# A change to a kernel

A Trainium2 kernel in raw Bass. Each change is traced through the code before it is run; then its result is given, and at the end why.

## The inputs

From the reference program:

~~~python
D_MODEL = 1024
BATCH = 1
SEQ = 256
DEPTH = 1
CHUNK = 64
MEM_LEN = 256
CONV_DIM = D_MODEL
CONV_WIDTH = 3
SB_HEADS = 16
SB_HEAD_DIM = 64
SB_DIM = SB_HEADS * SB_HEAD_DIM
SB_BLOCK = 128
X_HEADS = 4
X_HEAD_DIM = 256
X_DIM = X_HEADS * X_HEAD_DIM
N_BRANCH = 3
D_FF = 4 * D_MODEL
EPS = 1e-6
IN_SPLITS = [CONV_DIM, CONV_DIM, CONV_DIM, SB_DIM, SB_DIM, SB_DIM, X_DIM, N_BRANCH * D_MODEL]
IN_COLS = int(sum(IN_SPLITS))
DEPTH_2 = 2
FOX_HEADS = 8
FOX_HEAD_DIM = 64
FOX_WIDTH = FOX_HEADS * FOX_HEAD_DIM
RET_HEADS = 4
RET_HEAD_DIM = 128
RET_WIDTH = RET_HEADS * RET_HEAD_DIM
MIX_WIDTH = FOX_WIDTH + RET_WIDTH
IN_COLS_2 = 3 * FOX_WIDTH + FOX_HEADS + 4 * RET_WIDTH
D_FF_2 = 4 * D_MODEL
Q_BLOCK = 128
RET_CHUNK = 128
ROPE_BASE = 10000.0
LN_EPS = 1e-5
GN_EPS = 1e-5
DEEPNORM_ALPHA = (2 * DEPTH_2) ** 0.25
DEEPNORM_BETA = (8 * DEPTH_2) ** -0.25
_drawn_inputs = setup_inputs
def setup_inputs(seed=0):
    out = dict(first_inputs(seed))
    for name, value in second_inputs(seed + 1).items():
        if name != "x":
            out[name + "_2"] = value
    return out
def setup_inputs(seed=0):
    import zlib
    import numpy as np
    out = dict(_drawn_inputs(seed))
    spreads = {}
    factors = {'g_mix': 2.689,
     'g_mem': 8.0,
     'q_norm_g': 8.0,
     'k_norm_g': 8.0,
     'g_mlp': 3.034,
     'ret_gn_g_2': 8.0}
    for name, (base, spread) in spreads.items():
        noise = np.random.default_rng([zlib.crc32(name.encode()), seed]).standard_normal(out[name].shape)
        drawn = base * np.exp(spread * noise) if base else spread * noise
        out[name] = __import__('jax').numpy.asarray(drawn.astype(out[name].dtype))
    for name, factor in factors.items():
        out[name] = (out[name] * factor).astype(out[name].dtype)
    return out
~~~

## The kernel

This version passes the check below. Parts that the changes do not touch are left out, as marked.

~~~python
import numpy as np
import concourse.bass as bass
from concourse import mybir
from contextlib import ExitStack
F32 = mybir.dt.float32
F32R = mybir.dt.float32r
ALU = mybir.AluOpType
ACT = mybir.ActivationFunctionType
AX = mybir.AxisListType
P = 128
D = 1024
T = 256
KT = D // P
# ... lines 14 to 22 left out
SB0 = 10
# ... lines 24 to 28 left out
EVACS1, EVACS2 = 60, 12
FOX_HEADS, RET_HEADS = 8, 4
SB_PAIRS, X_HEADS = 8, 4
G_MIX, G_MEM, G_Q, G_K, CONVW = 0, 8, 16, 18, 20
# ... lines 33 to 39 stand in the diff
        self.eng, self.sem, self.base, self.n = eng, sem, base, 0
    def mark(self, ins):
        ins.then_inc(self.sem, 1)
        self.n += 1
    def settle(self):
        self.eng.wait_ge(self.sem, self.base + self.n)
def build(nc, mem_t, x_t, x, w1, w2, rows1, rows2, rows3, par1, par2, con1, con2, turns, out):
    with ExitStack() as ctx:
        def sb(name, shape, dt=F32):
            return ctx.enter_context(nc.sbuf_tensor(name, shape, dt))
        def sem(name):
            return ctx.enter_context(nc.semaphore(name))
# ... lines 52 to 59 left out
        B5, B6, B7 = (sb(f"B{i}", [P, KT, T]) for i in (5, 6, 7))
        spb = sb("spb", [P, 2, 2, 384])
        soft = sb("soft", [P, 2, 384])
        staged = sb("staged", [P, 2, 512])
        sqh = sb("sqh", [P, 2, 512])
        rs = sb("rs", [P, 3, T])
        cst = sb("cst", [P, CONSTS1])
        par = sb("par", [P, PARAMS1])
# ... lines 68 to 77 stand in the diff
        u, y = B4, B5
        kx, qx = B6, B7
        vx = B4[:, :, :].rearrange("p a t -> p (a t)")[:, 0:2 * D].rearrange("p (m n) -> p m n", m=2)
        ox = B3
# ... lines 82 to 91 left out
        hid_s = spb[:, :, :, :].rearrange("p a b t -> p (a b t)")[:, 0:1024].rearrange(
# ... lines 93 to 100 left out
        rott = soft[:, :, :].rearrange("p a t -> p (a t)")[:, 0:512].rearrange("p (h d j) -> p h d j", h=4, d=2)
# ... lines 102 to 107 left out
        con = B7[:, :, :].rearrange("p a t -> p (a t)")[:, 0:CONSTS2]
        cos_b = con[:, C_COS:C_COS + 128].rearrange("p (m j) -> p m j", m=2)
        sin_b = con[:, C_SIN:C_SIN + 256].rearrange("p (m d j) -> p m d j", m=2, d=2)
        decay = con[:, C_DECAY:C_DECAY + 4 * T].rearrange("p (h n) -> p h n", h=4)
        causal = con[:, C_CAUSAL:C_CAUSAL + 384]
        gate_rows = soft[0:FOX_HEADS, 0, 0:T]
# ... lines 114 to 119 stand in the diff
        aps = ctx.enter_context(nc.psum_tensor("aps", [P, 4, 512], F32))
        raw_loaded = [sem("raw_loaded0"), sem("raw_loaded1")]
        x_piece = [sem(f"x_piece{i}") for i in range(4)]
        w_piece = [sem(f"w_piece{i}") for i in range(8)]
        names = """qk_scaled front_g front_hi front_lo vs_var vs_log vs_scale mem_loaded x_loaded par_loaded cst_loaded con_loaded lpar_loaded out_stored
            hi_ready lo_ready gemm_done evac act_step dve_step pads
            nsq nsum nvar nlog nrow nt nhi nlo resid acc_ready sqsum rows_loaded gn_row_loaded
# ... lines 127 to 133 stand in the diff
            wf_hi_ready wf_lo_ready f_mm f_gate
            f_sp f_decay f_out f_in0 f_in1 fx_s fx_l fx_max fx_e fx_p fx_t fx_pt fx_o fx_ohi fx_oe
            rt_x rt_tr rt_c rg_sig rg_t rn_s rn_m rn_o gn_v gn_log gn_r gn_n gn_y gn_tr gn_hi gn_lo""".split()
# ... lines 137 to 142 left out
        def heads_bank(n, j):
            return aps[:, j if n < 3 else 2 + j, :]
        def acc(m, cp):
            return aps[:, 2 * m + cp, :]
# ... lines 147 to 150 left out
        def turned(m, j):
            return aps[:, 2 * m + j, :]
# ... lines 153 to 164 left out
        def retention_bank(h):
            return (aps[:, 0, :], aps[:, 1, :], gps[:, 1, :], gps[:, 3, :])[h]
        def retention_out(b):
            return (aps[:, 1, :], aps[:, 0, :])[b]
        def retention_turned(m):
            return aps[:, 2 + m, :]
        def rotated(u):
            return aps[:, 3 if u == 3 else 2, :]
        def blocks(cols):
            return [cols[:, t:t + 3:2].unsqueeze(2) for t in range(2)]
# ... lines 175 to 177 left out
        def _(sp):
# ... lines 179 to 189 left out
            sp.dma_start(cst[:, :], con1).then_inc(s["cst_loaded"], 16)
# ... lines 191 to 194 left out
            sp.dma_start(B7[:, :, :], mem_t.rearrange("(k p) t -> p k t", p=P)).then_inc(s["mem_loaded"], 16)
# ... lines 196 to 200 left out
            sp.wait_ge(s["sb_z"], SB_PAIRS)
# ... lines 202 to 209 left out
            sp.dma_start(g_mlp, rows1[0:1, :].to_broadcast([P, D])).then_inc(s["rows_loaded"], 16)
# ... lines 211 to 214 left out
            for ly in range(LAYERS):
# ... lines 216 to 226 left out
                sp.dma_start(gn_row, rows3[ly:ly + 1, :].to_broadcast([P, 4 * P])).then_inc(s["gn_row_loaded"], 16)
# ... lines 228 to 253 left out
        def _(act):
# ... lines 255 to 261 left out
            def split_gates(n):
                act.wait_ge(s["lpar_loaded"], 16 * (n + 1))
                act.activation(wf_hi[:, :], lpar[:, W_F:PARAMS2], ACT.Copy).then_inc(s["wf_hi_ready"], 1)
# ... lines 265 to 268 left out
            def evac(dst, src, done, scale=1.0):
                act.wait_ge(s["gemm_done"], done)
                act.activation(dst, src, ACT.Copy, scale=scale).then_inc(s["evac"], 1)
            def rsqrt_start(v, tmp, r0, done):
                st.mark(act.activation(tmp, v, ACT.Ln))
                st.settle()
                act.activation(r0, tmp, ACT.Exp, scale=-0.5).then_inc(done, 1)
            def squares(src, sq, q0, q1, done):
                act.activation(sq[:, 2 * q0:2 * q1, 0:T], src[:, 2 * q0:2 * q1, :], ACT.Square)\
                   .then_inc(done, 1)
# ... lines 279 to 335 left out
            def up_hi(n, ub, m):
                act.wait_ge(s["up_tr"], 2 * n + m + 1)
                act.activation(Q_hi[:, 0:4, m * P:(m + 1) * P], four(up_bank(0, m)), ACT.Copy)\
# ... lines 339 to 365 left out
                    split(h0, l0 + 33)
                    split_gates(n)
            def sb_out(i):
# ... lines 369 to 387 stand in the diff
                    for a in range(2):
                        c = 2 * m + a
                        ins = act.activation(B7[:, 4 + c, :], heads[:, m, a * T:(a + 1) * T], ACT.Square,
# ... lines 391 to 395 left out
            def cx_out(h):
                act.wait_ge(s["cx_o"], h + 1)
                act.activation(ox[:, 2 * h:2 * h + 2, :], two(aps[:, 2, :]), ACT.Copy)\
                   .then_inc(s["cx_oe"], 1)
            def cx_copy(h):
# ... lines 401 to 403 left out
                act.activation(xpt, aps[:, 3, :], ACT.Copy).then_inc(s["cx_pt"], 1)
            def cx_exp(h):
# ... lines 406 to 408 left out
                for t in range(2):
                    act.activation(xp[:, t, :], aps[:, h % 2, t * T:(t + 1) * T], ACT.Exp,
                                   bias=small[:, 1, 2 * h + t:2 * h + t + 1], scale=1.0 / 16,
                                   accum_out=small[:, 2, 2 * h + t:2 * h + t + 1]).then_inc(s["cx_exp"], 1)
            act.preload_act_table_set("natural_log_exp_and_others")
            def front_piece(k):
# ... lines 415 to 417 left out
                act.activation(Q_hi[:, k, :], B6[:, k, :], ACT.Identity, scale=par[:, G_MIX + k:G_MIX + k + 1])\
                   .then_inc(s["front_g"], 1)
                act.wait_ge(w_piece[k], 16)
                act.activation(w_hi[:, k // 4, c], raw[:, k // 4, c], ACT.Copy)\
                   .then_inc(s["hi_ready" if k % 4 == 3 else "front_hi"], 1)
            def values_out(j):
                for m in range(2):
                    act.wait_ge(s["gemm_done"], 2 * j + 2)
                    act.activation(chunk(vs, m, j), bank(2 * j + m), ACT.Identity,
                                   scale=small[:, 3, 2 + m:3 + m]).then_inc(s["evac"], 1)
# ... lines 428 to 449 left out
            for h in range(SQK, FFN1):
# ... lines 451 to 454 left out
                elif h < CC:
                    i = (h - SQK) // 2
                    if h % 2 == 0:
                        evac(qs[:, 2 * i:2 * i + 2, :], two(ps), h + 1, scale=0.125)
                    else:
                        evac(ks[:, 2 * i:2 * i + 2, :], two(ps), h + 1)
                elif h < CH:
                    i = h - CC
                    evac(u[:, 2 * i:2 * i + 2, 2:T + 2], two(ps), h + 1)
                elif h < MK:
# ... lines 465 to 468 left out
                elif h < MV or XQ <= h < XQ + 4:
# ... lines 470 to 475 left out
                elif h < XQ:
# ... lines 477 to 479 left out
                elif h < WO1:
# ... lines 481 to 485 left out
                    elif (h - 36) % 4 == 3:
# ... lines 487 to 490 left out
                elif h == WO1:
                    act.preload_act_table_set("natural_log_exp_and_others")
                if h in (GATED["conv"] + 4, WO1):
                    for m in range(2):
                        j = int(h == WO1)
                        act.wait_ge(s["mg_tr"], 2 * j + m + 1)
                        act.activation(operand(Q_hi, m, j), four(turned(m, j)), ACT.Copy)\
                           .then_inc(s["mg_hi"], 1)
                if h == MEM0:
                    act.wait_ge(s["mem_loaded"], 16)
                    for a in range(2):
# ... lines 502 to 515 stand in the diff
                    rms_hi(1, h - MEM0 - 2, B5, R_hi)
                if h in heads_ends:
                    head_log(heads_ends.index(h))
                if CV0 <= h < CV0 + 4:
# ... lines 520 to 522 left out
                    act.activation(R_hi[:, 2 * i:2 * i + 2, :], y[:, 2 * i:2 * i + 2, :], ACT.Copy)\
# ... lines 524 to 533 left out
                if h == GATED["x"] - 1:
                    act.wait_ge(s["gemm_done"], h + 1)
                    act.wait_ge(s["cx_oe"], X_HEADS)
                    for i in range(4):
                        act.activation(Q_hi[:, 2 * i:2 * i + 2, :], ox[:, 2 * i:2 * i + 2, :], ACT.Copy)\
# ... lines 539 to 546 left out
            for ly in range(LAYERS):
# ... lines 548 to 550 left out
                def fox_softplus():
                    act.wait_ge(s["f_gate"], ly + 1)
                    st.mark(act.activation(gate_tmp, gate_rows, ACT.Abs))
                    st.settle()
                    st.mark(act.activation(gate_tmp, gate_tmp, ACT.Exp, scale=-1.0))
                    st.settle()
                    act.activation(gate_tmp, gate_tmp, ACT.Ln, bias=one_col[0:FOX_HEADS, :]).then_inc(s["f_sp"], 1)
                def fox_out(c):
                    act.wait_ge(s["fx_o"], ly * 4 + c + 1)
                    act.activation(Q_hi[:, c, :], gps[:, 3, 0:T], ACT.Copy).then_inc(s["fx_ohi"], 1)
                def fox_copy(c):
                    act.wait_ge(s["fx_t"], ly * 4 + c + 1)
                    act.activation(fpt, aps[:, 2:4, 0:384], ACT.Copy).then_inc(s["fx_pt"], 1)
                def fox_exp(c):
                    act.wait_ge(s["fx_max"], ly * 4 + c + 1)
                    for hh in range(2):
                        for t, (c0, c1) in enumerate(((0, 128), (128, 384))):
                            i = 4 * c + 2 * hh + t
                            act.activation(fl[:, hh, c0:c1], fl[:, hh, c0:c1], ACT.Exp,
                                           bias=small[:, 1, i:i + 1], accum_out=small[:, 2, i:i + 1])\
                               .then_inc(s["fx_e"], 1)
                act.preload_act_table_set("natural_log_exp_and_others")
                def rotated_out(r):
                    act.wait_ge(s["rt_tr"], ly * 4 + r + 1)
                    act.activation((rq if r < 2 else rk)[:, :, (r % 2) * P:(r % 2 + 1) * P],
                                   four(rotated(r)), ACT.Copy).then_inc(s["rt_c"], 1)
                for l in range(LWO):
                    ps = bank(l + 2)
                    done = h0 + (l + 1)
# ... lines 580 to 588 left out
                    elif l == LRG + 1:
                        for m in range(2):
                            act.wait_ge(s["gemm_done"], done)
# ... lines 592 to 595 left out
                    if l == LFV + 1:
                        act.wait_ge(s["f_mm"], ly + 1)
                        act.activation(gate_rows, gps[0:FOX_HEADS, 3, 0:T], ACT.Identity,
                                       bias=lpar[0:FOX_HEADS, B_F:B_F + 1]).then_inc(s["f_gate"], 1)
# ... lines 600 to 615 left out
                for m in range(2):
# ... lines 617 to 620 left out
                    act.activation(gs[:, 36:40], gs[:, 52:56], ACT.Exp, scale=-0.5).then_inc(s["gn_log"], 1)
                for m in range(2):
                    gs = gn_stats[:, m, :]
                    act.wait_ge(s["gn_r"], ly * 2 + m + 1)
                    for h in range(RET_HEADS):
                        c = slice(h * P, (h + 1) * P)
                        ins = act.activation(ro[:, m, c], retention_out(m)[:, c], ACT.Identity,
                                             scale=gs[:, 44 + h:45 + h], bias=gs[:, 48 + h:49 + h])
# ... lines 629 to 643 left out
        def _(dve):
# ... lines 645 to 656 left out
            def newton(v, r0, a, r, done):
# ... lines 658 to 665 left out
                else:
                    ins.then_inc(done, 1)
# ... lines 668 to 716 left out
            def mlp_norm(last):
# ... lines 718 to 720 left out
                def rooted(m):
                    dve.wait_ge(s["t_sq"], 2 * m + 2)
                    st.settle()
                    dve.tensor_scalar(stats[:, m, 14:15], stats[:, m, 20:21], stats[:, m, 21:22],
                                      EPS_RMS, ALU.add, ALU.add).then_inc(s["t_var"], 1)
# ... lines 726 to 743 left out
            def layer_norm(n, out, hi, lo, last, amid=None):
# ... lines 745 to 756 left out
                def finished(m, j):
                    t = chunk(X, m, j)
                    dve.scalar_tensor_tensor(t, t, stats[:, m, 17:18], b_row[:, 512 * j:512 * (j + 1)],
                                             ALU.mult, ALU.add).then_inc(s["t_z"], 1)
# ... lines 761 to 788 left out
            def up(uu, par_, a):
                t0 = 4 * par_ + 2 * a
                dve.wait_ge(s["ffn_relu"], uu + 1)
                dve.tensor_tensor(hid_s[:, a, :], staged[:, a, :], staged[:, a, :], ALU.mult)\
# ... lines 793 to 795 left out
                dve.tensor_tensor(Q_lo[:, t0:t0 + 2, :], two(hid_s[:, a, :]),
                                  Q_hi[:, t0:t0 + 2, :].bitcast(F32), ALU.subtract)\
                   .then_inc(s["hidden"], 1)
            def up_square(ub, m):
                dve.wait_ge(s["ffn_relu"], ub + m + 1)
                dve.tensor_tensor(hid_s[:, m, :], staged[:, m, :], staged[:, m, :], ALU.mult)\
                   .then_inc(s["ffn_sq"], 1)
            def up_lo(ub, m):
                dve.wait_ge(s["ffn_hi"], ub + m + 1)
                t = Q_lo[:, 0:4, m * P:(m + 1) * P]
                dve.tensor_tensor(t, four(up_bank(0, m)),
                                  Q_hi[:, 0:4, m * P:(m + 1) * P].bitcast(F32), ALU.subtract)\
                   .then_inc(s["hidden"], 1)
            def ffn(h0, l0, n):
# ... lines 810 to 830 left out
                    up(ub + (14 + a), 1, a)
                    split(h0, l0 + 30 + a)
                if n < LAYERS:
# ... lines 834 to 866 stand in the diff
            def head_scale(n):
                dve.wait_ge(s["hd_var"], n + 1)
                dve.wait_ge(s["hd_log"], n + 1)
                newton(hd_v, hd_r0, hd_a, hd_r, s["hd_r"])
                dve.wait_ge(s["hd_r"], n + 1)
                for m in range(2):
                    for a in range(2):
                        c = 2 * m + a
                        t = heads[:, m, a * T:(a + 1) * T]
                        ins = dve.tensor_scalar(t, t, hd_r[:, c:c + 1], None, ALU.mult)
                ins.then_inc(s["hd_z"], 1)
            def head_gain(n):
# ... lines 879 to 882 left out
                for j in range(2):
                    dve.tensor_scalar(dst[:, 2 * p:2 * p + 2, j, :], two(heads_bank(n, j)),
                                      par[:, g + j:g + j + 1], None, ALU.mult).then_inc(s["hd_out"], 1)
            def cx_max(h):
                dve.wait_ge(s["cx_s"], h + 1)
                st.mark(dve.tensor_reduce(small[:, 0, 2 * h:2 * h + 2], two(aps[:, h % 2, :]),
                                          AX.X, ALU.max))
                st.settle()
                dve.tensor_scalar(small[:, 1, 2 * h:2 * h + 2], small[:, 0, 2 * h:2 * h + 2],
                                  -1.0 / 16, None, ALU.mult).then_inc(s["cx_max"], 1)
            def cx_scale(h):
                dve.wait_ge(s["cx_exp"], 2 * h + 2)
                st.mark(dve.reciprocal(small[:, 3, 2 * h:2 * h + 2], small[:, 2, 2 * h:2 * h + 2]))
                st.settle()
                for t in range(2):
                    ins = dve.tensor_scalar(xp[:, t, :], xp[:, t, :],
                                            small[:, 3, 2 * h + t:2 * h + t + 1], None, ALU.mult)
                ins.then_inc(s["cx_p"], 1)
            def front_piece(k):
                c = slice(k % 4 * 512, k % 4 * 512 + 512)
                dve.wait_ge(s["front_g"], k + 1)
                dve.scalar_tensor_tensor(Q_lo[:, k, :], B6[:, k, :], par[:, G_MIX + k:G_MIX + k + 1],
                                         Q_hi[:, k, :].bitcast(F32), ALU.mult, ALU.subtract)
# ... lines 906 to 909 left out
                dve.tensor_tensor(w_lo[:, k // 4, c], raw[:, k // 4, c], w_hi[:, k // 4, c].bitcast(F32),
                                  ALU.subtract).then_inc(s["lo_ready" if k % 4 == 3 else "front_lo"], 1)
# ... lines 912 to 919 left out
            dve.tensor_scalar(small[:, 0, 0:2], aps[:, 2, 0:2], 1.0 / D, EPS_RMS, ALU.mult, ALU.add)\
# ... lines 921 to 925 left out
            def scaled_half(i):
# ... lines 927 to 929 left out
                dve.scalar_tensor_tensor(dst[:, 0:2, :], two(gps[:, h % 3, :]), factor, rows(2, 2),
                                         ALU.mult, ALU.mult).then_inc(s["qk_scaled"], 1)
# ... lines 932 to 945 left out
            rms_lo(0, 3, B4, H_hi, H_lo)
            split(0, 7)
            dve.wait_ge(s["nlo"], 4)
# ... lines 949 to 964 stand in the diff
                    sg = two(staged[:, staged_n % 2, :])
                    staged_n += 1
                    if h < CB:
                        t = u[:, 2 * i:2 * i + 2, 2:T + 2]
                        dve.wait_ge(s["pads"], 1)
                        dve.tensor_tensor(t, t, sg, ALU.mult).then_inc(s["staged_free"], 1)
                        dve.wait_ge(s["staged_free"], staged_n)
                        for tap in (2, 1, 0):
                            for k in (2 * i, 2 * i + 1):
                                wc = par[:, CONVW + 8 * tap + k:CONVW + 8 * tap + k + 1]
                                if tap == 2:
                                    ins = dve.tensor_scalar(y[:, k, :], u[:, k, 2:T + 2], wc, None, ALU.mult)
                                else:
                                    ins = dve.scalar_tensor_tensor(y[:, k, :], u[:, k, tap:T + tap], wc,
                                                                   y[:, k, :], ALU.mult, ALU.add)
                            st.mark(ins)
                            st.settle()
                    else:
                        t = y[:, 2 * i:2 * i + 2, :]
                        dve.tensor_tensor(t, t, sg, ALU.mult).then_inc(s["staged_free"], 1)
                elif 36 <= h < WO1 and (h - 36) % 4 == 3:
                    for m in range(2):
# ... lines 987 to 990 left out
                        if h < GATED["x"]:
                            dve.tensor_tensor(t, sg, gg, ALU.mult).then_inc(s["staged_free"], 1)
                        else:
                            st.mark(dve.tensor_tensor(sg, sg, gg, ALU.mult))
                            st.settle()
                            dve.tensor_tensor(t, t, sg, ALU.add).then_inc(s["staged_free"], 1)
# ... lines 997 to 999 left out
                if h in (GATED["conv"] + 4, WO1):
                    for m in range(2):
                        j = int(h == WO1)
                        dve.wait_ge(s["mg_hi"], 2 * j + m + 1)
                        dve.tensor_tensor(operand(Q_lo, m, j), four(turned(m, j)),
                                          operand(Q_hi, m, j).bitcast(F32), ALU.subtract)\
# ... lines 1006 to 1011 left out
                if MEM0 + 2 <= h < MEM0 + 6:
                    q = h - MEM0 - 2
                    rms_tile(q, B7, B5, g_mem)
# ... lines 1015 to 1061 left out
            for ly in range(LAYERS):
# ... lines 1063 to 1066 left out
                def fox_decays():
# ... lines 1068 to 1070 left out
                    dve.tensor_tensor_scan(decays, one_col[0:FOX_HEADS, :].to_broadcast([FOX_HEADS, T]),
                                           gate_tmp, 0.0, ALU.mult, ALU.subtract).then_inc(s["f_decay"], 1)
                def fox_max(c):
# ... lines 1074 to 1087 left out
                    dve.tensor_tensor(diagonal, diagonal, block_mask, ALU.add).then_inc(s["fx_l"], 1)
# ... lines 1089 to 1095 left out
                def fox_scale(c):
# ... lines 1097 to 1102 left out
                    dve.tensor_tensor(fl[:, :, 128:384], fl[:, :, 128:384], second.to_broadcast([P, 2, T]),
                                      ALU.mult).then_inc(s["fx_p"], 1)
                def fox_out(c):
                    dve.wait_ge(s["fx_ohi"], ly * 4 + (c + 1))
                    dve.tensor_tensor(Q_lo[:, c, :], gps[:, 3, 0:T], Q_hi[:, c, :].bitcast(F32),
                                      ALU.subtract).then_inc(s["fx_oe"], 1)
                def rotate(u):
# ... lines 1110 to 1120 left out
                    dve.tensor_tensor(x, x, rott, ALU.add).then_inc(s["rt_x"], 1)
# ... lines 1122 to 1160 left out
                def gn_moments(m):
# ... lines 1162 to 1171 left out
                    dve.tensor_scalar(gs[:, 32:36], gs[:, 25:32:2], EPS_GN, None, ALU.add).then_inc(s["gn_v"], 1)
# ... lines 1173 to 1179 left out
                def gn_gated(m):
                    dve.wait_ge(s["gn_n"], ly * 2 + m + 1)
                    dve.tensor_tensor(ro[:, m, :], ro[:, m, :], rg[:, m, :], ALU.mult).then_inc(s["gn_y"], 1)
                def gn_lo(m):
                    dve.wait_ge(s["gn_hi"], ly * 2 + m + 1)
                    dve.tensor_tensor(operand(Q_lo, m, 1), four(retention_turned(m)),
                                      operand(Q_hi, m, 1).bitcast(F32), ALU.subtract).then_inc(s["gn_lo"], 1)
# ... lines 1187 to 1205 left out
        def _(pool):
            for ly in range(LAYERS):
# ... lines 1208 to 1210 left out
                pool.dma_start(B6[:, 0:4, :], turns[ly:ly + 1, 0:4, :].to_broadcast([P, 4, T])).then_inc(s["f_in0"], 16)
                pool.dma_start(B6[:, 4:8, :], turns[ly:ly + 1, 4:8, :].to_broadcast([P, 4, T])).then_inc(s["f_in1"], 16)
        @block.tensor
        def _(pe):
# ... lines 1215 to 1276 left out
            def turn_merged(j, m):
                pe.wait_ge(s["mg"], 2 * j + m + 1)
                for k in range(4):
                    ins = pe.transpose(turned(m, j)[:, k * P:(k + 1) * P],
                                       chunk(merged, m, j)[:, k * P:(k + 1) * P], ident)
# ... lines 1282 to 1293 left out
            def sum_tiles(src, tiles, out, start, stop):
                for k in tiles:
                    ins = pe.matmul(out, ones, src[:, k, 0:T], start=(start and k == tiles[0]),
                                    stop=(stop and k == tiles[-1]))
                return ins
            def ffn(h0, l0, n, src, ready, count, after):
# ... lines 1300 to 1322 left out
                for m in range(2):
                    pe.wait_ge(s["ffn_sq"], ub + m + 1)
                    for k in range(4):
                        ins = pe.transpose(up_bank(0, m)[:, k * P:(k + 1) * P],
                                           hid_s[:, m, k * P:(k + 1) * P], ident)
# ... lines 1328 to 1333 left out
                    down(hf, l0 + 8, 1, uf + 4)
                    up(hf, l0 + 10, 1, uf + 3)
                    down(hf, l0 + 12, 0, uf + 6)
# ... lines 1337 to 1365 stand in the diff
                                    start=False, stop=True)
                ins.then_inc(s["sb_o"], 1)
# ... lines 1368 to 1374 stand in the diff
                    for a in range(2):
                        for m in range(2):
                            c = a * T + m * P
                            ins = pe.transpose(heads_bank(n, j)[:, c:c + P],
                                               heads[:, m, a * T + j * P:a * T + (j + 1) * P], ident)
                ins.then_inc(s["hd_tr"], 1)
            def cx_scores(h):
# ... lines 1382 to 1384 left out
                for t in range(2):
                    for j in range(2):
                        ins = pe.matmul(aps[:, h % 2, t * T:(t + 1) * T],
# ... lines 1388 to 1390 left out
            def cx_transpose(h):
# ... lines 1392 to 1396 left out
                for m in range(2):
                    for t in range(2):
                        ins = pe.transpose(aps[:, 3, m * T + t * P:m * T + (t + 1) * P],
                                           xp[:, t, m * P:(m + 1) * P], ident)
                ins.then_inc(s["cx_t"], 1)
            def cx_values(h):
# ... lines 1403 to 1405 left out
                for j in range(2):
                    for m in range(2):
                        c = h * 256 + j * P
                        ins = pe.matmul(aps[:, 2, j * T:(j + 1) * T], vx[:, m, c:c + P],
# ... lines 1410 to 1428 left out
            for m in range(2):
                for j in range(2):
                    pe.matmul(aps[:, 2, m:m + 1], B5[:, j, m * P:(m + 1) * P], one_col,
                              start=(m == 0 and j == 0), stop=(j == 1), skip_group_check=True)
            sum_tiles(B5, (0, 1), aps[:, 3, 0:T], True, True).then_inc(s["nsum"], 1)
            for h in range(2, FFN1):
# ... lines 1435 to 1449 left out
                elif h < XQ + 4:
                    g = (h - XQ) % 2
                    tokens_half(0, h, g, ((h - g) % 3, (h - g + 1) % 3), H_hi, H_lo, h - 1 if g == 0 else None)
                elif h < WO1:
# ... lines 1454 to 1458 left out
                    elif h < GATED["conv"]:
                        if h == GATED["sb"] + 2:
                            pe.wait_ge(s["sb_olo"], SB_PAIRS)
# ... lines 1462 to 1473 left out
                elif h < WO1 + 2:
# ... lines 1475 to 1483 left out
                elif h == WO1 + 2:
# ... lines 1485 to 1491 left out
                if h == MEM0 + 2:
                    pe.wait_ge(s["nrow"], 1)
                    pe.wait_ge(s["sqsum"], 2)
                    sum_tiles(B5, (0, 1), aps[:, 3, 0:T], True, True).then_inc(s["nsum"], 1)
                if SB0 <= h <= SB0 + 18 and h % 2 == 0:
                    t = (h - SB0) // 2
                    if t >= 2:
                        sb_values(t - 2)
                    if t < SB_PAIRS:
                        if t % 2 == 0:
                            pe.wait_ge(s["evac"], SQK + t + 2)
# ... lines 1503 to 1510 stand in the diff
                if x0 + 2 <= h < x0 + 2 + X_HEADS:
                    cx_values(h - x0 - 2)
                if x0 + 1 <= h < x0 + 1 + X_HEADS:
# ... lines 1514 to 1519 left out
            for ly in range(LAYERS):
# ... lines 1521 to 1524 left out
                def fox_scores(c):
                    if c >= 1:
                        pe.wait_ge(s["fx_l"], ly * 4 + c)
                    for hh in range(2):
                        q, k = (b[64 * hh:64 * hh + 64, c, :] for b in (fq, fk))
                        pe.matmul(aps[:, hh, 0:128], q[:, 0:128], k[:, 0:128], start=True, stop=False,
                                  skip_group_check=True)
                        ins = pe.matmul(aps[:, hh, 128:384], q[:, 128:256], k, start=False, stop=True,
                                        skip_group_check=True)
                    ins.then_inc(s["fx_s"], 1)
                def fox_transpose(c):
# ... lines 1536 to 1539 left out
                    for hh in range(2):
                        for j in range(3):
                            ins = pe.transpose(aps[:, 2 + hh, j * P:(j + 1) * P],
                                               fl[:, hh, j * P:(j + 1) * P], ident)
                    ins.then_inc(s["fx_t"], 1)
                def fox_values(c):
# ... lines 1546 to 1548 left out
                    for hh in range(2):
                        d = 64 * (2 * c + hh)
                        o = gps[64 * hh:64 * hh + 64, 3, :]
                        pt = fpt[:, hh, :]
# ... lines 1553 to 1556 left out
                def turn_rotated(u):
                    pe.wait_ge(s["rt_x"], ly * 4 + u + 1)
                    for h in range(RET_HEADS):
                        c = slice(h * P, (h + 1) * P)
                        ins = pe.transpose(rotated(u)[:, c], turning[:, u, c], ident)
                    ins.then_inc(s["rt_tr"], 1)
                def retention_values(m):
                    o = retention_out(m)
                    for h in range(RET_HEADS):
# ... lines 1566 to 1568 left out
                        if m == 1:
                            ins = pe.matmul(o[:, c], inner[:, h, 256:384], rv[:, 1, c], start=False, stop=True,
                                            skip_group_check=True)
# ... lines 1572 to 1611 left out
                for l in range(LWO):
# ... lines 1613 to 1622 left out
                    elif l == LFV + 1:
# ... lines 1624 to 1631 left out
                    elif l in (LFQ, LFK, LFQ2, LFK2):
                        rows_first(g0, p + l, b, H_hi, H_lo)
                    elif l == LRV:
                        tokens_half(g0, p + l, 0, (b, (b + 1) % 3), H_hi, H_lo, ly * 2 + 1, "rg_t")
                    elif l % 2 == 0:
# ... lines 1637 to 1667 left out
                ffn(g0, p + LFFN, ly + 1, X, s["t_z"], 4 * (1 + 2 * ly),
                    (N_LN + 2 * ly + 1, 0, X, s["t_z"], 4 * (2 + 2 * ly)) if ly + 1 < LAYERS else None)
def shape_constants():
# ... lines 1671 to 1680 stand in the diff
    ang = np.arange(T, dtype=np.float32).reshape(2, P, 1) * inv
    cos, sin = np.cos(ang).transpose(1, 0, 2), np.sin(ang).transpose(1, 0, 2)
    c2[:, C_COS:C_COS + P] = cos.reshape(P, -1)
    c2[:, C_SIN:C_SIN + 2 * P] = np.stack([-sin, sin], axis=2).reshape(P, -1)
    log_g = np.log(1.0 - 2.0 ** (-5.0 - np.arange(RET_HEADS)))
    diff = np.arange(T)[None, :] - i[:, None]
    for h in range(RET_HEADS):
        c2[:, C_DECAY + h * T:C_DECAY + (h + 1) * T] = np.where(
            diff >= 0, np.exp(log_g[h] * np.maximum(diff, 0)) * P ** -0.5, 0.0)
    block = np.where(i[None, :] <= i[:, None], 0.0, -3.0e38)
    c2[:, C_CAUSAL:C_CAUSAL + P] = block
    c2[:, C_CAUSAL + 2 * P:C_CAUSAL + 3 * P] = block
    return c1, c2
def kernel(**inputs):
    import concourse.bacc as bacc
    from concourse.bass_utils import run_bass_kernel_spmd as run
    a = {k: np.ascontiguousarray(v) for k, v in inputs.items()}
# ... lines 1698 to 1703 left out
    def value_halves(w):
        return np.concatenate([deep_halves(w[:, c:c + 512]) for c in range(0, w.shape[1], 512)])
# ... lines 1706 to 1716 left out
    w1 = np.concatenate(
        [value_halves(win[:, 5 * D:6 * D]), np.stack([sq, sk], axis=1).reshape(-1, P, HALF), c_c, c_h, c_b, value_halves(kv[:, :D]),
# ... lines 1719 to 1723 left out
    for ly in range(LAYERS):
        w = a["w_in_2"][ly]
        fq, fk = halves(w[:, 0:512]), halves(w[:, 512:1024])
        w2.append(np.concatenate(
# ... lines 1728 to 1731 left out
    w2 = np.concatenate(w2)
    def cols(v):
        return v.reshape(-1, P).T
    par1 = np.concatenate([cols(a[n]) for n in ("g_mix", "g_mem", "q_norm_g", "k_norm_g")]
# ... lines 1736 to 1754 left out
~~~

## The check

Each version is built for the chip and then run in the instruction-level simulator with its race detector on. The run must end, and the outputs must be finite and agree with the reference within bounds. A version can fail by a data race, a semaphore race, a deadlock, NaN or inf, wrong values, a read of memory that it has not written, or a refusal by the build. The simulator fills memory that was never written with NaN and refuses most reads of bytes that still belong to an earlier tile.

## Change 1, to the kernel above

~~~diff
--- before.py
+++ after.py
@@ -33,7 +33,7 @@
 PARAMS1 = 44
 B_F, W_F, PARAMS2 = 0, 1, 65
 N_MLP, N_END, N_LN = 0, 1, 2
-C_ID, C_GT, C_LE, C_ONE, C_PAST, CONSTS1 = 0, 128, 256, 384, 512, 640
+C_ID, C_PAST, C_KEEP, C_ONE, CONSTS1 = 0, 128, 256, 384, 640
 C_COS, C_SIN, C_DECAY, C_CAUSAL, CONSTS2 = 0, 128, 384, 1408, 1792
 class Steps:
     def __init__(self, eng, sem, base=0):
@@ -68,10 +68,9 @@
         lpar = sb("lpar", [P, PARAMS2])
         wf_hi, wf_lo = sb("wf_hi", [P, PARAMS2 - W_F], F32R), sb("wf_lo", [P, PARAMS2 - W_F], F32R)
         small = sb("small", [P, 4, 16])
-        ident, gt = cst[:, C_ID:C_ID + P], cst[:, C_GT:C_GT + P]
-        le_one = cst[:, C_LE:C_LE + 2 * P]
-        le, ones = cst[:, C_LE:C_LE + P], cst[:, C_ONE:C_ONE + P]
+        ident, ones = cst[:, C_ID:C_ID + P], cst[:, C_ONE:C_ONE + P]
         past = cst[:, C_PAST:C_PAST + P]
+        keep = cst[:, C_KEEP:C_KEEP + 384]
         one_col = cst[:, C_ONE:C_ONE + 1]
         qs, ks = B1, B2
         vs = B3[:, :, :].rearrange("p a t -> p (a t)").rearrange("p (m n) -> p m n", m=2)
@@ -114,6 +113,7 @@
         gate_tmp = soft[0:FOX_HEADS, 1, 0:T]
         decays = rs[:, :, :].rearrange("p a t -> p (a t)")[0:FOX_HEADS, 256:512]
         bias = B6[:, :, :].rearrange("p h (t k) -> p h t k", t=2)
+        sb_pt = B7[:, 0:3, :].rearrange("p a t -> p (a t)").rearrange("p (h n) -> p h n", h=2)
         fl = spb[:, 0, :, :]
         fpt = spb[:, 1, :, :]
         gps = ctx.enter_context(nc.psum_tensor("gps", [P, 4, 512], F32))
@@ -127,7 +127,7 @@
             t_sq t_var t_log t_z t_tr
             up_tr
             staged_free conv_y cv_hi cv_lo
-            sb_z sb_sp sb_soft sb_lb sb_t sb_arg sb_e sb_a sb_o sb_ohi sb_olo
+            sb_z sb_past sb_full sb_sp sb_sum sb_suffix sb_arg sb_e sb_t sb_pt sb_o sb_ohi sb_olo
             hd_sq hd_var hd_log hd_r hd_z hd_tr hd_out
             cx_s cx_max cx_exp cx_p cx_t cx_pt cx_o cx_oe ox_hi ox_lo
             mg mg_tr mg_hi mg_lo ffn_relu ffn_sq ffn_hi hidden
@@ -369,19 +369,29 @@
                 act.wait_ge(s["sb_o"], i + 1)
                 act.activation(Q_hi[:, i, :], gps[:, 3, 0:T], ACT.Copy).then_inc(s["sb_ohi"], 1)
             def sb_softplus(i):
+                b = spb[:, i % 2, :, :]
                 act.wait_ge(s["sb_z"], i + 1)
                 if i >= 2:
-                    act.wait_ge(s["sb_o"], i - 1)
-                b = spb[:, i % 2, :, :]
-                st.mark(act.activation(b, aps[:, 0:2, 0:384], ACT.Abs))
+                    act.wait_ge(s["sb_t"], i - 1)
+                act.activation(b[:, :, 128:256], aps[:, 0:2, 128:256], ACT.Copy).then_inc(s["sb_full"], 1)
+                act.wait_ge(s["sb_full"], i + 1)
+                act.wait_ge(s["sb_past"], i + 1)
+                if i >= 1:
+                    act.wait_ge(s["sb_arg"], i)
+                st.mark(act.activation(soft[:, :, :], b, ACT.Abs))
                 st.settle()
-                st.mark(act.activation(b, b, ACT.Exp, scale=-1.0))
+                st.mark(act.activation(soft[:, :, :], soft[:, :, :], ACT.Exp, scale=-1.0))
                 st.settle()
-                act.activation(b, b, ACT.Ln, bias=one_col).then_inc(s["sb_sp"], 1)
+                act.activation(soft[:, :, :], soft[:, :, :], ACT.Ln, bias=one_col).then_inc(s["sb_sp"], 1)
             def sb_exp(i):
                 act.wait_ge(s["sb_arg"], i + 1)
                 b = spb[:, i % 2, :, :]
                 act.activation(b, b, ACT.Exp).then_inc(s["sb_e"], 1)
+            def sb_copy(i):
+                act.wait_ge(s["sb_t"], i + 1)
+                if i >= 1:
+                    act.wait_ge(s["sb_o"], i)
+                act.activation(sb_pt, aps[:, 2:4, 0:384], ACT.Copy).then_inc(s["sb_pt"], 1)
             def head_squares(n):
                 act.wait_ge(s["evac"], heads_ends[n] + 1)
                 for m in range(2):
@@ -502,14 +512,19 @@
                         squares(B7, B5, 2 * a, 2 * a + 2, s["nsq"])
                 if h == MEM0 + 2:
                     rms_start(1)
-                if SB0 <= h <= SB0 + 18 and h % 2 == 0:
+                if SB0 <= h <= SB0 + 18:
                     t = (h - SB0) // 2
-                    if t >= 2:
-                        sb_out(t - 2)
-                    if t < SB_PAIRS:
-                        sb_softplus(t)
-                    if 1 <= t <= SB_PAIRS:
-                        sb_exp(t - 1)
+                    if h % 2 == 0:
+                        if t >= 2:
+                            sb_out(t - 2)
+                        if t < SB_PAIRS:
+                            sb_softplus(t)
+                    elif t < SB_PAIRS:
+                        if t >= 1:
+                            sb_copy(t - 1)
+                        sb_exp(t)
+                    else:
+                        sb_copy(t - 1)
                 if h + 4 < FFN1 + 2:
                     split(0, h + 4)
                 if MEM0 + 2 <= h < MEM0 + 6:
@@ -834,33 +849,31 @@
                     split(h0, l0 + 32)
                     split(h0, l0 + 33)
                     split_gates(n)
-            diag2 = past.unsqueeze(1).to_broadcast([P, 2, P])
-            def mask_diagonals(b, done):
-                for hh in range(2):
-                    t = b[:, hh, :].rearrange("p (c n) -> p c n", c=3)[:, 0:3:2, :]
-                    ins = dve.tensor_tensor(t, t, diag2, ALU.mult)
-                ins.then_inc(done, 1)
             def sb_out(i):
                 dve.wait_ge(s["sb_ohi"], i + 1)
                 dve.tensor_tensor(Q_lo[:, i, :], gps[:, 3, 0:T], Q_hi[:, i, :].bitcast(F32),
                                   ALU.subtract).then_inc(s["sb_olo"], 1)
-            def sb_parts(i):
-                b, z = spb[:, i % 2, :, :], aps[:, 0:2, 0:384]
-                dve.wait_ge(s["sb_sp"], i + 1)
-                if i >= 1:
-                    dve.wait_ge(s["sb_t"], i)
-                st.mark(dve.scalar_tensor_tensor(soft[:, :, :], z, 0.0, b, ALU.max, ALU.add))
-                st.settle()
-                mask_diagonals(soft, s["sb_soft"])
-                dve.scalar_tensor_tensor(b, z, 0.0, b, ALU.min, ALU.subtract).then_inc(s["sb_lb"], 1)
+            def sb_masked(i):
+                b = spb[:, i % 2, :, :].rearrange("p h (c n) -> p h c n", c=3)
+                z = aps[:, 0:2, 0:384].rearrange("p h (c n) -> p h c n", c=3)
+                dve.wait_ge(s["sb_z"], i + 1)
+                if i >= 2:
+                    dve.wait_ge(s["sb_t"], i - 1)
+                dve.tensor_tensor(b[:, :, 0:3:2, :], z[:, :, 0:3:2, :],
+                                  past.unsqueeze(1).unsqueeze(1).to_broadcast([P, 2, 2, P]), ALU.add)\
+                   .then_inc(s["sb_past"], 1)
             def sb_arg(i):
                 b = spb[:, i % 2, :, :]
-                dve.wait_ge(s["sb_t"], i + 1)
-                dve.wait_ge(s["sb_lb"], i + 1)
-                dve.tensor_tensor(b, b, aps[:, 2:4, 0:384], ALU.subtract).then_inc(s["sb_arg"], 1)
-            def sb_mask(i):
-                dve.wait_ge(s["sb_e"], i + 1)
-                mask_diagonals(spb[:, i % 2, :, :], s["sb_a"])
+                dve.wait_ge(s["sb_sp"], i + 1)
+                dve.scalar_tensor_tensor(soft[:, :, :], b, 0.0, soft[:, :, :], ALU.max, ALU.add)\
+                   .then_inc(s["sb_sum"], 1)
+                dve.wait_ge(s["sb_sum"], i + 1)
+                for hh in range(2):
+                    ins = dve.tensor_tensor_scan(soft[:, hh, ::-1], keep[:, ::-1], soft[:, hh, ::-1], 0.0,
+                                                 ALU.mult, ALU.add)
+                ins.then_inc(s["sb_suffix"], 1)
+                dve.wait_ge(s["sb_suffix"], i + 1)
+                dve.tensor_tensor(b, b, soft[:, :, :], ALU.subtract).then_inc(s["sb_arg"], 1)
             def head_var(n):
                 dve.wait_ge(s["hd_sq"], n + 1)
                 dve.tensor_scalar(hd_v, hd_sum, 1.0 / 256, EPS_RMS, ALU.mult, ALU.add).then_inc(s["hd_var"], 1)
@@ -949,16 +962,15 @@
             dve.memset(u[:, :, 0:2], 0.0).then_inc(s["pads"], 1)
             staged_n = 0
             for h in range(SQK, FFN1):
-                if SB0 <= h <= SB0 + 18 and h % 2 == 0:
+                if SB0 <= h <= SB0 + 18:
                     t = (h - SB0) // 2
-                    if t >= 2:
-                        sb_out(t - 2)
-                    if 1 <= t <= SB_PAIRS:
-                        sb_arg(t - 1)
-                    if t < SB_PAIRS:
-                        sb_parts(t)
-                    if 1 <= t <= SB_PAIRS:
-                        sb_mask(t - 1)
+                    if h % 2 == 0:
+                        if t >= 2:
+                            sb_out(t - 2)
+                        if t < SB_PAIRS:
+                            sb_masked(t)
+                    elif t < SB_PAIRS:
+                        sb_arg(t)
                 if CH <= h < MK:
                     dve.wait_ge(s["evac"], h + 1)
                     i = (h - CH) % 4
@@ -1337,29 +1349,31 @@
                 last_down(l0 + 30, 1, ub + 16)
             def sb_scores(i):
                 if i >= 1:
-                    pe.wait_ge(s["sb_lb"], i)
+                    pe.wait_ge(s["sb_past"], i)
+                    pe.wait_ge(s["sb_full"], i)
                 for hh in range(2):
                     q, k = qs[64 * hh:64 * hh + 64, i, :], ks[64 * hh:64 * hh + 64, i, :]
-                    pe.matmul(aps[:, hh, 0:256], k[:, 0:128], q, start=True, stop=True)
-                    ins = pe.matmul(aps[:, hh, 256:384], k[:, 128:256], q[:, 128:256],
-                                    start=True, stop=True)
+                    pe.matmul(aps[:, hh, 0:128], q[:, 0:128], k[:, 0:128], start=True, stop=False,
+                              skip_group_check=True)
+                    ins = pe.matmul(aps[:, hh, 128:384], q[:, 128:256], k, start=False, stop=True,
+                                    skip_group_check=True)
                 ins.then_inc(s["sb_z"], 1)
-            def sb_between(i):
-                pe.wait_ge(s["sb_soft"], i + 1)
+            def sb_transpose(i):
+                pe.wait_ge(s["sb_e"], i + 1)
                 if i >= 1:
-                    pe.wait_ge(s["sb_arg"], i)
+                    pe.wait_ge(s["sb_pt"], i)
                 for hh in range(2):
-                    pe.matmul(aps[:, 2 + hh, 0:384], gt, soft[:, hh, :], start=True, stop=False)
-                    ins = pe.matmul(aps[:, 2 + hh, 128:256], ones, soft[:, hh, 256:384],
-                                    start=False, stop=True)
+                    for j in range(3):
+                        ins = pe.transpose(aps[:, 2 + hh, j * P:(j + 1) * P],
+                                           spb[:, i % 2, hh, j * P:(j + 1) * P], ident)
                 ins.then_inc(s["sb_t"], 1)
             def sb_values(i):
-                pe.wait_ge(s["sb_a"], i + 1)
+                pe.wait_ge(s["sb_pt"], i + 1)
                 if i >= 1:
                     pe.wait_ge(s["sb_olo"], i)
                 for hh in range(2):
                     c = (2 * i + hh) * 64
-                    a = spb[:, i % 2, hh, :]
+                    a = sb_pt[:, hh, :]
                     out = gps[64 * hh:64 * hh + 64, 3, :]
                     pe.matmul(out[:, 0:256], vs[:, 0, c:c + 64], a[:, 0:256], start=True, stop=False)
                     ins = pe.matmul(out[:, 128:256], vs[:, 1, c:c + 64], a[:, 256:384],
@@ -1368,7 +1382,8 @@
             def turn_heads(n):
                 pe.wait_ge(s["hd_z"], n + 1)
                 if n == 0:
-                    pe.wait_ge(s["sb_lb"], SB_PAIRS)
+                    pe.wait_ge(s["sb_past"], SB_PAIRS)
+                    pe.wait_ge(s["sb_full"], SB_PAIRS)
                 else:
                     pe.wait_ge(s["hd_out"], 2 * n)
                 for j in range(2):
@@ -1503,8 +1518,8 @@
                         if t == 0:
                             pe.wait_ge(s["nrow"], 2)
                         sb_scores(t)
-                    if 1 <= t <= SB_PAIRS:
-                        sb_between(t - 1)
+                if SB0 + 3 <= h <= SB0 + 17 and h % 2:
+                    sb_transpose((h - SB0 - 3) // 2)
                 if h - 2 in heads_ends:
                     turn_heads(heads_ends.index(h - 2))
                 x0 = X0
@@ -1671,10 +1686,9 @@
     i = np.arange(P)
     c1 = np.zeros((P, CONSTS1), np.float32)
     c1[:, C_ID:C_ID + P] = np.eye(P)
-    c1[:, C_GT:C_GT + P] = i[:, None] > i[None, :]
-    c1[:, C_LE:C_LE + P] = i[:, None] <= i[None, :]
-    c1[:, C_ONE:C_ONE + P] = 1.0
-    c1[:, C_PAST:C_PAST + P] = i[:, None] < i[None, :]
+    c1[:, C_PAST:C_PAST + P] = np.where(i[None, :] < i[:, None], 0.0, -3.0e38)
+    c1[:, C_KEEP:C_KEEP + 384] = 1.0
+    c1[:, C_KEEP + 127:C_KEEP + 384:256] = 0.0
     c2 = np.zeros((P, CONSTS2), np.float32)
     half = P // 2
     inv = np.float32(10000.0) ** (-np.arange(half, dtype=np.float32) / np.float32(half))
~~~

### Trace

1. The hunks, in order.
- Constants: `C_GT` and `C_LE` go. `C_PAST`=128, `C_KEEP`=256 (384 wide), `C_ONE`=384, `CONSTS1`=640.
- Views: `keep` = `cst[:, 256:640]`, and `ones` = `cst[:, 384:512]` lies inside it.
- `sb_pt` is a new view of `B7[:, 0:3, :]`, shape [P, 2, 384].
- The semaphore names are replaced.
- ACT: `sb_softplus` copies block 1 of the scores into `spb` and works in `soft`. `sb_copy` is new and moves `aps` banks 2 and 3 into `sb_pt`.
- ACT schedule: `sb_copy` and `sb_exp` run on odd h.
- DVE: `sb_masked` is new, `sb_arg` gains a reversed scan, and the mask functions go. The schedule changes to match.
- PE: the scores become query-major, `sb_transpose` replaces `sb_between`, `sb_values` reads `sb_pt`, and the `turn_heads` waits change.
- PE schedule: `sb_transpose((h - SB0 - 3) // 2)` runs at odd h from 13 to 27.
- Host: `past` becomes an additive 0 / -3e38 mask, and `keep` is ones with two zeros.

2. Is `ones` still all ones? `c1[:, C_KEEP + 127:C_KEEP + 384:256] = 0.0` zeroes columns 383 and 639. Columns 384 to 511 stay 1.0, so `ones` and `one_col` keep their values.

3. Values. Columns 0:128 hold queries 0-127 against keys 0-127. Columns 128:384 hold queries 128-255 against all keys.
- `past` is added to blocks 0 and 2, with 0 where key < query.
- The reversed scan computes state = keep·state + soft. It resets at column 383, which is the start, and at column 127, so the suffix sums are inclusive and kept apart for each query block.
- `b - soft` is z_j − softplus(z_j) − Σ_{k>j} softplus, the quantity the old `min`/`subtract` and `gt` matmul formed.
- A masked entry has |b| = 3e38, exp gives 0 and Ln(1) = 0, so its softplus is 0, its argument is −3e38 and Exp gives 0. Everything stays finite.
- After the transpose, `a[:, 0:256]` is keys 0-127 against queries 0-255 and `a[:, 256:384]` is keys 128-255 against queries 128-255, the layout that `sb_values` expects.

4. PSUM flags in `sb_scores`. The first matmul clears the bits of bank hh. The second has `start=False` and writes columns 128:384. By the Trainium skill, "PSUM — Partial Sum Buffer", such a matmul overwrites where the bit is clear, so the scores are right.

5. Banks 0 and 1. After `sb_z` = i+1, ACT copies `aps[:, 0:2, 128:256]`, while DVE in `sb_masked` reads `z[:, :, 0:3:2, :]`, which is columns 0:128 and 256:384 of the same two banks on all 128 partitions.
- For i = 0 each waits only on `sb_z` ≥ 1. For i ≥ 2 each adds `sb_t` ≥ i−1.
- ACT's `wait_ge(s["sb_past"], i + 1)` stands after the copy, and DVE never waits on `sb_full`.
- At h = 12 (i = 1), ACT comes from `sb_exp(0)` and DVE from `sb_arg(0)`, and both are released by the same `sb_z` = 2.
- The Trainium skill, "PSUM — Partial Sum Buffer", states that a ScalarE read and a VectorE read of one bank × quadrant collide, even at disjoint columns.
- The removed `sb_parts` kept the two apart with `dve.wait_ge(s["sb_sp"], i + 1)`, and no printed wait replaces it. This is an unordered bank conflict on every pair.

6. Deadlock? With SB0 = 10, the PE order is: scores(0) at h=10, scores(1) at h=12, transpose(0) at h=13, values(0) then scores(2) at h=14.
- The ACT order is: softplus(0) at h=10, exp(0) at h=11, softplus(1) at h=12, copy(0) and exp(1) at h=13, out(0) and softplus(2) at h=14.
- transpose(0) needs `sb_e` = 1 from ACT h=11. copy(0) needs `sb_t` = 1 from PE h=13. values(0) needs `sb_pt` = 1 from ACT h=13. softplus(2) needs `sb_t` ≥ 1.
- Last trip: at h=27, t = 8, so ACT takes the `else` branch, `sb_copy(7)`. PE runs transpose(7) at h=27 and values(7) at h=28.
- Among the printed waits no cycle forms. The GEMM waits between them are left out.

7. `soft` and `spb`.
- ACT's Abs overwrites `soft` after `sb_arg` ≥ i, the last DVE read for pair i−1.
- DVE reads `soft` after `sb_sp`, and its own chain is held by `sb_sum` and `sb_suffix`. `sb_suffix` sits on the second scan, and the skill lists the VectorE queue as strict FIFO.
- Slot i%2 of `spb` is rewritten after `sb_t` ≥ i−1, which is the transpose of pair i−2.
- DVE's `sb_arg` read of ACT's block 1 follows `sb_full` through `sb_sp`. These close.

8. Banks 2 and 3. transpose(i) waits on `sb_pt` ≥ i, and copy(i) waits on `sb_t` ≥ i+1. `turn_heads(0)` writes banks 0 and 1 (`j if n < 3`) after `sb_past` and `sb_full` reach 8. The later writers `aps[:, 3, 0:T]` at `MEM0 + 2` and the cx stages depend on constants that are left out.

9. Who else writes B7? The sync queue runs `sp.dma_start(B7[:, :, :], mem_t...)`, at about line 195. That comes before `sp.wait_ge(s["sb_z"], SB_PAIRS)` at about line 201 of the same queue.
- ACT reads B7 in `squares(B7, B5, ...)` at `h == MEM0`, and DVE reads it in `rms_tile(q, B7, B5, g_mem)` at MEM0+2 to MEM0+5.
- `sb_copy` now writes `B7[:, 0:3, :]` at h = 13, 15, …, 27. Its waits are `sb_t` and `sb_o`, and neither is `mem_loaded`.
- If MEM0 is after h=13, the write is unordered with the DMA and overwrites the memory tokens.
- If MEM0 lies early, as `pe.wait_ge(s["nrow"], 2)` before scores(0) suggests, the order depends on `rms_tile` finishing before h=13.
- The same buffer is also `qx`, and `head_squares` writes `B7[:, 4 + c, :]`, which is outside rows 0:3.
- MEM0 and the waits before the DMA are left out, so this stays open.

10. Legality. `sb_masked` has one PSUM input and 4-dimensional patterns. The scan's two SBUF inputs both start at partition 0. The transposes read fp32 from SBUF and write fp32 to PSUM. On a negative step in a scan operand the Trainium skill does not say.

11. Weighing. Constants, arithmetic, PSUM flags and the semaphore chain close. The fault that stands in the printed lines is step 5: ACT's copy and DVE's masked add both read `aps` banks 0 and 1 after one `sb_z` increment, with nothing ordering them, from pair 0 at h = 10 onward. It is met before the possible B7 hazard of step 9, which first arises at h = 13 and would also be a race. The forecast is a data race of the PSUM bank kind. A pass remains possible if the detector lets two reads of disjoint columns go by.

Verdict before the run: it fails with a data race (chance of passing: 27 in 100).

### Result

The version failed with a data race.

~~~text
PsumBankConflict: PSUM bank conflict (core 0): DVE READ(aps) and the earlier Activation READ(aps) both use PSUM bank 4, partitions 0-31, and nothing orders them: the earlier instruction is Activation instruction #54 and engine DVE is only synchronized with Activation instructions through #51.
Prior Instruction I-455 : ACT Activation wait:S[sb_z]>=1 out=[dt.float32@spb_set+128:[[1536, 128], [384, 2], [1, 128]]] in=[dt.float32@aps_set+128:[[2048, 128], [512, 2], [1, 128]], 0, 1, 0] func=ActivationFunctionType.Copy  update:S[sb_full]++1
Current Instruction I-1926 : DVE TensorTensor wait:S[sb_z]>=1 out=[dt.float32@spb_set:[[1536, 128], [384, 2], [256, 2], [1, 128]]] in=[dt.float32@aps_set:[[2048, 128], [256, 4], [1, 128]], dt.float32@cst_set+128:[[640, 128], [0, 2], [0, 2], [1, 128]]] op=AluOpType.add  update:S[sb_past]++1
~~~

## Trying a fix

Step 5 found it. I-455 is the Copy of pair 0 (`sb_full`) and I-1926 the add in `sb_masked(0)`; both wait only for `sb_z` at 1. Bank 4 is `aps` bank 0, after four `gps` banks; DVE knows Activation only through #51, not #54.

~~~diff
--- before.py
+++ after.py
@@ -374,7 +374,7 @@
                 if i >= 2:
                     act.wait_ge(s["sb_t"], i - 1)
+                act.wait_ge(s["sb_past"], i + 1)
                 act.activation(b[:, :, 128:256], aps[:, 0:2, 128:256], ACT.Copy).then_inc(s["sb_full"], 1)
                 act.wait_ge(s["sb_full"], i + 1)
-                act.wait_ge(s["sb_past"], i + 1)
                 if i >= 1:
                     act.wait_ge(s["sb_arg"], i)
~~~

The Copy of each pair now starts after the masked add, and `sb_scores` still waits for both before the banks are rewritten. ACT already waited for `sb_past` in the same function, and `sb_masked` never waits for `sb_full`, so no cycle is added. What remains is whatever the first report hid: the reuse of `B7` by `sb_pt`, likely covered by the earlier norm stages, and the reversed scan. A pass is more likely than not. Chance of passing: 77 in 100.

The patched version passed the check.

The run confirms that the moved `sb_past` wait puts ACT's copy after DVE's add; the patched version was not run on a chip. The patch cures the fault for all eight pairs and gives up only the overlap of these two reads. The rest of the change stays. That earlier norm stages protect `B7` is a guess at left-out lines: the passing run reported no race there, but does not show what orders it.

## Why change 1 failed

The deciding rule is in the message and in the Trainium skill, "PSUM — Partial Sum Buffer": two engines must not use one bank × 32-partition quadrant at the same time, even when both only read and the columns are disjoint. Before the change, DVE's reads in `sb_parts` waited on `sb_sp`, which ACT raised only after its `Abs` read of those banks.

A chip can meet this fault: by that page, overlapping reads raise `PSUM_COLLISION` (status 1004) and mostly return wrong data, and a shared release makes overlap likely (not run).

The trace in hindsight. Step 5 decided it, and the lost `sb_sp` wait is as the diff shows it. One word of step 8 is doubtful: it calls the write of `aps[:, 3, 0:T]` at `MEM0 + 2` a later writer, while `pe.wait_ge(s["nrow"], 2)` before `sb_scores(0)` suggests that it comes earlier; `MEM0` is not printed.

Steps 6, 8 and 9 rested partly on left-out lines (the GEMM waits, `MEM0`, the waits before the `mem_t` DMA) and said so. The result settles step 11's doubt: the detector does refuse two reads of disjoint columns in one bank. The second suspicion, `sb_copy` writing `B7[:, 0:3, :]` in step 9, stands unchanged in the patched version, and the race detector reported nothing there. The reversed scan of step 10 also stands there and builds and simulates; its behaviour on a chip is not run.

To carry over. When a change lets two engines use one PSUM bank × quadrant, as here where ScalarE and VectorE share the evacuation of one result, check that waits, direct or through a chain, put one access after the other has completed, reads and writes alike. A shared wait on the matmul and disjoint columns do not keep them off the same bank × quadrant.
